# A change to a kernel

A Trainium2 kernel in Tile. Each change is traced through the code before it is run; then its result is given, and at the end why.

## The reference

~~~python
import jax, jax.numpy as jnp
from jax import lax
import numpy as np
D_MODEL = 1024
BATCH = 1
SEQ = 1024
DEPTH = 2
N_MIXERS = 2
N_ATTN_LAYERS = (DEPTH + 1) // 2
N_POOL_LAYERS = DEPTH // 2
GRID_W = 64
EPS = 1e-6
HEAD_DIM = 64
N_HEADS = D_MODEL // HEAD_DIM
N_KV_HEADS = 4
GQA_GROUP = N_HEADS // N_KV_HEADS
Q_BLOCK = 128
ROPE_THETA = 10000.0
ROPE_PAIRS = HEAD_DIM // 4
QKV_DIM = (N_HEADS + 2 * N_KV_HEADS) * HEAD_DIM
POOL_WINDOWS = (2, 4, 8, 16)
N_POOL_GROUPS = len(POOL_WINDOWS)
POOL_GROUP_W = D_MODEL // N_POOL_GROUPS
MEM_LEN = 256
X_HEADS = 4
X_HEAD_DIM = D_MODEL // X_HEADS
D_FF = 2816
CONV_W = 3
kernel_name = "hybrid_axial_gqa_pool_encoder"
def rmsnorm(x, gain):
    x32 = x.astype(jnp.float32)
    y = x32 * lax.rsqrt(jnp.mean(x32 * x32, axis=-1, keepdims=True) + EPS)
    return (y * gain.astype(jnp.float32)).astype(x.dtype)
def axial_rope_tables(seq_len):
    n_rows = seq_len // GRID_W
    row = jnp.repeat(jnp.arange(n_rows, dtype=jnp.float32), GRID_W)
    col = jnp.tile(jnp.arange(GRID_W, dtype=jnp.float32), n_rows)
    inv_freq = ROPE_THETA ** (-jnp.arange(ROPE_PAIRS, dtype=jnp.float32) / ROPE_PAIRS)
    ang = jnp.stack([row[:, None] * inv_freq, col[:, None] * inv_freq], axis=1)
    return jnp.cos(ang), jnp.sin(ang)
def apply_axial_rope(x, cos, sin):
    b, s, h, d = x.shape
    xs = x.astype(jnp.float32).reshape(b, s, h, 2, 2, ROPE_PAIRS)
    x1, x2 = xs[..., 0, :], xs[..., 1, :]
    c = cos[None, :, None]
    sn = sin[None, :, None]
    out = jnp.stack([x1 * c - x2 * sn, x2 * c + x1 * sn], axis=-2)
    return out.reshape(b, s, h, d).astype(x.dtype)
def axial_gqa_attention(h, w_qkv, q_gain, k_gain, w_o):
    b, s, _ = h.shape
    qkv = h @ w_qkv
    q_end = N_HEADS * HEAD_DIM
    k_end = q_end + N_KV_HEADS * HEAD_DIM
    q = qkv[..., :q_end].reshape(b, s, N_HEADS, HEAD_DIM)
    k = qkv[..., q_end:k_end].reshape(b, s, N_KV_HEADS, HEAD_DIM)
    v = qkv[..., k_end:].reshape(b, s, N_KV_HEADS, HEAD_DIM)
    q = rmsnorm(q, q_gain)
    k = rmsnorm(k, k_gain)
    cos, sin = axial_rope_tables(s)
    q = apply_axial_rope(q, cos, sin) * (HEAD_DIM ** -0.5)
    k = apply_axial_rope(k, cos, sin)
    n_blk = s // Q_BLOCK
    qb = q.reshape(b, n_blk, Q_BLOCK, N_KV_HEADS, GQA_GROUP, HEAD_DIM).transpose(1, 0, 3, 4, 2, 5)
    kt = k.transpose(0, 2, 1, 3)
    vt = v.transpose(0, 2, 1, 3)
    def attend_block(q_blk):
        scores = jnp.einsum('bkgqd,bksd->bkgqs', q_blk, kt).astype(jnp.float32)
        p = jax.nn.softmax(scores, axis=-1).astype(vt.dtype)
        return jnp.einsum('bkgqs,bksd->bkgqd', p, vt)
    o = lax.map(attend_block, qb)
    o = o.transpose(1, 0, 4, 2, 3, 5).reshape(b, s, N_HEADS * HEAD_DIM)
    return o @ w_o
def multiscale_pool_mixer(h, w_grp, scale):
    b, s, d = h.shape
    hg = h.astype(jnp.float32).reshape(b, s, N_POOL_GROUPS, POOL_GROUP_W)
    csum = jnp.concatenate(
        [jnp.zeros((b, 1, N_POOL_GROUPS, POOL_GROUP_W), jnp.float32), jnp.cumsum(hg, axis=1)], axis=1)
    t = jnp.arange(s)[:, None]
    win = jnp.array(POOL_WINDOWS, dtype=jnp.int32)[None, :]
    lo = jnp.clip(t - win // 2, 0, s)
    hi = jnp.clip(t + win - win // 2, 0, s)
    s_hi = jnp.take_along_axis(csum, hi[None, :, :, None], axis=1)
    s_lo = jnp.take_along_axis(csum, lo[None, :, :, None], axis=1)
    count = (hi - lo).astype(jnp.float32)[None, :, :, None]
    mixed = (s_hi - s_lo) / count - hg
    y = jnp.einsum('bsgc,gcd->bsgd', mixed, w_grp.astype(jnp.float32)).reshape(b, s, d)
    return (y * scale.astype(jnp.float32)).astype(h.dtype)
def memory_cross_attention(h, mem_n, w_q, w_kv, w_o):
    b, s, _ = h.shape
    m = mem_n.shape[1]
    q = (h @ w_q).reshape(b, s, X_HEADS, X_HEAD_DIM) * (X_HEAD_DIM ** -0.5)
    kv = mem_n @ w_kv
    k = kv[..., :D_MODEL].reshape(b, m, X_HEADS, X_HEAD_DIM)
    v = kv[..., D_MODEL:].reshape(b, m, X_HEADS, X_HEAD_DIM)
    scores = jnp.einsum('bshd,bmhd->bhsm', q, k).astype(jnp.float32)
    p = jax.nn.softmax(scores, axis=-1).astype(v.dtype)
    o = jnp.einsum('bhsm,bmhd->bshd', p, v).reshape(b, s, D_MODEL)
    return o @ w_o
def conv_gated_ffn(h, w_up, conv_w, conv_b, w_down):
    u = h @ w_up
    up = jnp.pad(u, ((0, 0), (1, 1), (0, 0)))
    u = up[:, :-2] * conv_w[0] + up[:, 1:-1] * conv_w[1] + up[:, 2:] * conv_w[2] + conv_b
    gate, val = u[..., :D_FF], u[..., D_FF:]
    return (jax.nn.silu(gate) * val) @ w_down
def setup_inputs(seed: int = 0) -> dict:
    key = jax.random.key(seed)
    ks = jax.random.split(key, 24)
    f32 = jnp.float32
    def nrm(k, shape, scale):
        return jax.random.normal(k, shape, f32) * scale
    def gain(k, shape):
        return 1.0 + 0.05 * jax.random.normal(k, shape, f32)
    na, nb = N_ATTN_LAYERS, N_POOL_LAYERS
    return {
        "x": nrm(ks[0], (BATCH, SEQ, D_MODEL), 1.0),
        "mem": nrm(ks[1], (BATCH, MEM_LEN, D_MODEL), 1.0),
        "attn_norm": gain(ks[2], (na, D_MODEL)),
        "attn_w_qkv": nrm(ks[3], (na, D_MODEL, QKV_DIM), D_MODEL ** -0.5),
        "attn_q_gain": gain(ks[4], (na, HEAD_DIM)),
        "attn_k_gain": gain(ks[5], (na, HEAD_DIM)),
        "attn_w_o": nrm(ks[6], (na, N_HEADS * HEAD_DIM, D_MODEL), (N_HEADS * HEAD_DIM) ** -0.5),
        "pool_norm": gain(ks[7], (nb, D_MODEL)),
        "pool_w": nrm(ks[8], (nb, N_POOL_GROUPS, POOL_GROUP_W, POOL_GROUP_W), POOL_GROUP_W ** -0.5),
        "pool_scale": gain(ks[9], (nb, D_MODEL)),
        "xattn_norm": gain(ks[10], (DEPTH, D_MODEL)),
        "mem_norm": gain(ks[11], (DEPTH, D_MODEL)),
        "xattn_w_q": nrm(ks[12], (DEPTH, D_MODEL, D_MODEL), D_MODEL ** -0.5),
        "xattn_w_kv": nrm(ks[13], (DEPTH, D_MODEL, 2 * D_MODEL), D_MODEL ** -0.5),
        "xattn_w_o": nrm(ks[14], (DEPTH, D_MODEL, D_MODEL), D_MODEL ** -0.5),
        "ffn_norm": gain(ks[15], (DEPTH, D_MODEL)),
        "ffn_w_up": nrm(ks[16], (DEPTH, D_MODEL, 2 * D_FF), D_MODEL ** -0.5),
        "ffn_conv_w": nrm(ks[17], (DEPTH, CONV_W, 2 * D_FF), CONV_W ** -0.5),
        "ffn_conv_b": nrm(ks[18], (DEPTH, 2 * D_FF), 0.02),
        "ffn_w_down": nrm(ks[19], (DEPTH, D_FF, D_MODEL), D_FF ** -0.5),
        "final_norm": gain(ks[20], (D_MODEL,)),
    }
def reference(x, mem, attn_norm, attn_w_qkv, attn_q_gain, attn_k_gain, attn_w_o,
              pool_norm, pool_w, pool_scale,
              xattn_norm, mem_norm, xattn_w_q, xattn_w_kv, xattn_w_o,
              ffn_norm, ffn_w_up, ffn_conv_w, ffn_conv_b, ffn_w_down,
              final_norm):
    ia = 0
    ib = 0
    for i in range(DEPTH):
        if i % N_MIXERS == 0:
            x = x + axial_gqa_attention(rmsnorm(x, attn_norm[ia]), attn_w_qkv[ia],
                                        attn_q_gain[ia], attn_k_gain[ia], attn_w_o[ia])
            ia += 1
        else:
            x = x + multiscale_pool_mixer(rmsnorm(x, pool_norm[ib]), pool_w[ib], pool_scale[ib])
            ib += 1
        x = x + memory_cross_attention(rmsnorm(x, xattn_norm[i]), rmsnorm(mem, mem_norm[i]),
                                       xattn_w_q[i], xattn_w_kv[i], xattn_w_o[i])
        x = x + conv_gated_ffn(rmsnorm(x, ffn_norm[i]), ffn_w_up[i], ffn_conv_w[i],
                               ffn_conv_b[i], ffn_w_down[i])
    return rmsnorm(x, final_norm)
_drawn_inputs = setup_inputs
def setup_inputs(seed=0):
    import zlib
    import numpy as np
    out = dict(_drawn_inputs(seed))
    spreads = {}
    factors = {'attn_norm': 8.0,
     'attn_q_gain': 8.0,
     'attn_k_gain': 8.0,
     'xattn_norm': 7.677,
     'mem_norm': 5.33,
     'ffn_conv_b': 9.59,
     'pool_norm': 3.791,
     'pool_scale': 3.934,
     'ffn_norm': 3.691}
    for name, (base, spread) in spreads.items():
        noise = np.random.default_rng([zlib.crc32(name.encode()), seed]).standard_normal(out[name].shape)
        drawn = base * np.exp(spread * noise) if base else spread * noise
        out[name] = __import__('jax').numpy.asarray(drawn.astype(out[name].dtype))
    for name, factor in factors.items():
        out[name] = (out[name] * factor).astype(out[name].dtype)
    return out
~~~

## The kernel

This version passes the check below. Parts that the changes do not touch are left out, as marked.

~~~python
from contextlib import ExitStack
from functools import partial
import numpy as np
import concourse.bass as bass
import concourse.tile as tile
from concourse import mybir
from concourse.masks import make_identity
F32 = mybir.dt.float32
F32R = mybir.dt.float32r
AF = mybir.ActivationFunctionType
OP = mybir.AluOpType
AX = mybir.AxisListType
P = 128
D = 1024
S = 1024
NT = S // P
# ... lines 17 to 21 left out
NKV = 4
# ... lines 23 to 26 left out
XH = 4
XHD = D // XH
FF = 2816
NF = FF // P
PAD = 8
PIECE = P - 2 * PAD
NPIECE = -(-S // PIECE)
LAST = S - (NPIECE - 1) * PIECE
POOL_ORDER = ((0, "rest"), (2, "stage"), (3, "split"), (5, "norm"), (1, "fetch"), (10, "go"), (6, "split2"),
              (4, "stage2"), (12, "go2"), (4, "out"), (1, "scale"), (2, "mix"), (5, "turn"))
TA, E0, ES, EN = 0, 3, 2, 3
N_SLOTS = 20
def rope_tables():
    rows = S // GRID_W
# ... lines 41 to 45 left out
    cos = np.stack([c, c], axis=2).reshape(S, HD)
    sin = np.stack([-s, s], axis=2).reshape(S, HD)
    return np.ascontiguousarray(np.concatenate([cos, sin], axis=1).astype(np.float32))
def band_table():
    t = np.arange(S)
    parts = []
    for w in WINDOWS:
        lo, hi = np.clip(t - w // 2, 0, S), np.clip(t + w - w // 2, 0, S)
        inside = (t[:, None] >= lo[None, :]) & (t[:, None] < hi[None, :])
        b = inside / (hi - lo)[None, :].astype(np.float64) - np.eye(S)
        first, last = np.zeros((P, PIECE)), np.zeros((P, LAST))
        first[PAD:] = b[:P - PAD, :PIECE]
        last[:LAST + PAD] = b[S - LAST - PAD:, S - LAST:]
        parts += [b[PIECE - PAD:2 * PIECE + PAD, PIECE:2 * PIECE], first, last]
    return np.ascontiguousarray(np.concatenate(parts, axis=1).astype(np.float32))
def skewed(n, *stages):
    for step in range(n + max(lag for lag, _ in stages)):
# ... lines 63 to 65 left out
class Slots:
# ... lines 67 to 72 left out
    def get(self):
        i = min(self.whole(), key=lambda i: max(self.freed[i, 0], self.freed[i, 1]))
        del self.freed[i, 0], self.freed[i, 1]
# ... lines 76 to 78 left out
    def get_half(self):
        h = min(self.freed, key=lambda h: (self.freed[h], (h[0], 1 - h[1]) in self.freed))
        del self.freed[h]
# ... lines 82 to 90 left out
class Seven:
    LO, HI = slice(0, 512), slice(512, 1024)
    def __init__(self, kn, w, columns, X, Xd, gain):
        self.kn, self.nc, self.R = kn, kn.nc, kn.R
        self.w, self.columns, self.X, self.Xd, self.gain = w, columns, X, Xd, gain
        self.H, self.raws, self.ops, self.bank, self.spare, self.ps, self.r = {}, {}, {}, {}, [], {}, {}
    def rows(self, t):
        self.nc.sync.dma_start(out=self.Xd[t * P:(t + 1) * P, :], in_=self.X[t])
        self.r[t] = self.kn.row_rstd(self.X[t])
    def norm(self, t):
        x = self.X[t]
        self.nc.vector.scalar_tensor_tensor(x, x, self.r.pop(t), self.gain, op0=OP.mult, op1=OP.mult)
    def turn(self, t):
        self.ps[t] = [self.kn.psB() for _ in range(2)]
        for b in range(NK):
            self.nc.tensor.transpose(self.ps[t][b // 4][:, b % 4 * P:(b % 4 + 1) * P],
                                     self.X[t][:, b * P:(b + 1) * P], self.kn.ident)
    def parts(self, name, t):
        if name not in self.H:
            self.H[name] = [self.R.get(), self.R.get()]
        return (self.R.v(s, 4)[:, :, t // 2 * P:(t // 2 + 1) * P] for s in self.H[name])
    def keep(self, name, t, src):
        self.kn.hi_lo(*self.parts(name, t), src.rearrange("p (a b) -> p a b", a=4))
    def late(self, name, t):
        lo, hi = self.LO, self.HI
        src = {"T2": self.X[t][:, hi], "T3": self.X[t][:, lo], "T4": self.X[t - 1][:, hi]}[name]
        self.keep(name, t, src)
    def sub(self, e, out, p, q):
        e.tensor_tensor(out=out, in0=p, in1=q, op=OP.subtract)
    def take1(self, t):
        nc, ps, lo, hi = self.nc, self.ps[t], self.LO, self.HI
        x, y = self.X[t - t % 2], self.X[t]
        nc.scalar.copy(y[:, lo], ps[0])
        if t % 2:
            self.sub(nc.vector, x[:, lo], ps[0], x[:, lo])
            self.sub(nc.vector, y[:, hi], ps[1], x[:, lo])
            self.sub(nc.vector, y[:, lo], ps[1], y[:, lo])
    def take2(self, t):
        nc, ps, lo, hi = self.nc, self.ps.pop(t), self.LO, self.HI
        x, y = self.X[t - t % 2], self.X[t]
        if t % 2 == 0:
            nc.scalar.copy(y[:, hi], ps[1])
            self.keep("B11", t, ps[0])
            self.keep("B21", t, ps[1])
        else:
            self.keep("T1", t, x[:, lo])
            self.keep("B22", t, ps[1])
            if t < 4:
                self.fourth(nc.gpsimd, t)
    def fourth(self, e, t):
        x, y, hi = self.X[t - 1], self.X[t], self.HI
        self.sub(e, x[:, hi], x[:, hi], y[:, hi])
    def load(self, f, js=(0, 1)):
        tiles = self.raws.setdefault(f, [])
        more = len(js) if js == (0,) else 4 - len(tiles)
        tiles.extend(self.spare.pop(0) if self.spare else self.kn.scr() for _ in range(more))
        for j in js:
            c = self.columns(f)[j]
            src = self.w[:, c:c + P].rearrange("(k p) n -> p k n", p=P)
            self.nc.sync.dma_start(out=tiles[j].rearrange("p (k n) -> p k n", k=NK), in_=src)
# ... lines 151 to 163 stand in the diff
        for name in names:
            h = self.ops[f, name] = self.R.get_half()
            self.kn.hi_lo(*self.halves(h), self.blocks(f)[name])
    def product(self, f, left, right, out, start):
        R = self.R
        ah, al = (x.rearrange("p (k n) -> p k n", k=4) for x in self.halves(self.ops[f, left]))
        bh, bl = (R.v(s, 4) for s in self.H[right])
        for k in range(4):
            self.kn.mm3(out, ah[:, k], al[:, k], bh[:, k], bl[:, k], start and k == 0, k == 3, not start)
        R.put_half(self.ops.pop((f, left)))
    @staticmethod
    def half(u, h):
        return u.rearrange("p (t h c) -> p h t c", h=2, c=P)[:, h]
    def put(self, u, h, p):
        self.nc.scalar.copy(self.half(u, h), p.rearrange("p (t c) -> p t c", c=P))
    def add(self, u, h, p):
        u = self.half(u, h)
        self.nc.vector.tensor_tensor(out=u, in0=p.rearrange("p (t c) -> p t c", c=P), in1=u, op=OP.add)
    def p2(self, f):
        x = self.kn.psA()[:, :512]
        self.product(f, "A12", "B21", x, True)
        u = self.bank[f] = {"g": self.kn.scr()}
        return lambda: self.put(u["g"], 0, x)
    def p1(self, f):
        u = self.bank[f]
        z = u["z"] = self.kn.psB()
        self.product(f, "A11", "B11", z, True)
        return lambda: self.add(u["g"], 0, z)
    def p5(self, f):
        u = self.bank[f]
        y = u["y"] = self.kn.psB()
        self.product(f, "S1", "T1", y, True)
        u["v"] = self.kn.scr()
        return lambda: self.put(u["v"], 1, y)
    def p6(self, f):
        u = self.bank[f]
        self.product(f, "S2", "T2", u["z"], False)
        return lambda: self.put(u["g"], 1, u["z"])
    def p3(self, f):
        u = self.bank[f]
        self.product(f, "S4", "B22", u["y"], False)
        return lambda: self.add(u["g"], 1, u["y"])
    def p7(self, f):
        u = self.bank[f]
        self.product(f, "S3", "T3", u["z"], False)
        return lambda: self.add(u["v"], 1, u["z"])
    def p4(self, f):
# ... lines 211 to 222 stand in the diff
            gemm(n, t)
            free(n, t)
            u = turns.get(i)
            if u is not None:
                self.turn(u)
            extras.get(i, lambda: None)()
            add(n, t)
            if n:
                self.rows(t)
            if u is not None:
                self.take1(u)
            if n:
                self.norm(t)
            if u is not None:
                self.take2(u)
        dve = self.nc.vector
        read = {2: self.p2(0), 1: self.p1(0)}
        self.turn(t)
        read[2]()
        self.take1(t)
        self.take2(t)
        split(0, "S1")
        read[2], read[0], read[5] = self.p2(1), self.p1(1), self.p5(0)
        read[2]()
        late("T2", t)
        split(0, "S2")
        read[1]()
        late("T2", 5)
        read[6] = self.p6(0)
        split(0, "S4")
        read[0]()
        late("T3", 1)
        late("T3", 3)
        read[5]()
# ... lines 257 to 296 stand in the diff
    def __init__(self, ctx, tc, a, out):
        self.ctx, self.tc, self.nc, self.a, self.out = ctx, tc, tc.nc, a, out
        pool = lambda name, **k: ctx.enter_context(tc.tile_pool(name=name, bufs=1, **k))
        self.cst = pool("cst")
        self.rp = pool("rslots")
        self.fp = pool("fp")
        self.st = pool("st")
        self.R = Slots([self.rp.tile([P, 2048], F32R, name=f"R{i}") for i in range(N_SLOTS)])
        nc = self.nc
        self.ident = self.cst.tile([P, P], F32, name="ident")
        make_identity(nc, self.ident)
        self.mh = self.cst.tile([P, 8], F32, name="mh")
        nc.vector.memset(self.mh, -0.5)
    def psA(self):
        return self.ps.tile([P, 1024], F32, name="pA", bufs=self.banks[0])
    def psB(self):
        return self.ps.tile([P, 512], F32, name="pB", bufs=self.banks[1])
    def psum(self, name, *banks):
        self.banks = banks
        self.ps = self.tc.tile_pool(name=name, bufs=1, space=bass.MemoryType.PSUM, reuse_waits="tile")
        return self.ps
    def scr(self):
        return self.fp.tile([P, 1024], F32, name="scr", bufs=6)
    def stat(self, n, name):
        return self.st.tile([P, n], F32, name=name, bufs=4)
    def hi_lo(self, hi, lo, src, scale=None):
        nc = self.nc
        if scale is None:
            nc.scalar.activation(hi, src, AF.Copy)
            nc.vector.tensor_tensor(out=lo, in0=src, in1=hi.bitcast(F32), op=OP.subtract)
        else:
            nc.scalar.activation(hi, src, AF.Copy, scale=scale)
            nc.vector.scalar_tensor_tensor(lo, src, scale, hi.bitcast(F32), op0=OP.mult, op1=OP.subtract)
    def load_w(self, hi, lo, src, a):
        rv = self.scr().rearrange("p (a b) -> p a b", a=a)
        self.nc.sync.dma_start(out=rv, in_=src)
        self.hi_lo(hi, lo, rv)
    def load_piece(self, w, c0, slots):
        src = w[:, c0:c0 + 256].rearrange("(k p) n -> p k n", p=P)
        h, l = (self.R_(s).rearrange("p (a b) -> p a b", a=8) for s in slots)
        for g in range(2):
            self.load_w(h[:, 4 * g:4 * g + 4], l[:, 4 * g:4 * g + 4], src[:, 4 * g:4 * g + 4, :], 4)
    def stage_piece(self, w, c0, slots, gs=(0, 1)):
        src = w[:, c0:c0 + 256].rearrange("(k p) n -> p k n", p=P)
        h, l = (self.R_(s).rearrange("p (a b) -> p a b", a=8) for s in slots)
        parts = []
        for g in gs:
            raw = self.scr().rearrange("p (a b) -> p a b", a=4)
            self.nc.sync.dma_start(out=raw, in_=src[:, 4 * g:4 * g + 4, :])
            parts.append(lambda raw=raw, g=g: self.hi_lo(h[:, 4 * g:4 * g + 4], l[:, 4 * g:4 * g + 4], raw))
        return parts
    def R_(self, s):
        return self.R.tiles[s] if isinstance(s, int) else s
    def load_rows(self, w, n):
        slots = [self.R.get() for _ in range(4)]
        src = w[:, n * 512:(n + 1) * 512].rearrange("(k p) n -> p k n", p=P)
        for g in range(2):
            h, l = (self.R.v(s, 4) for s in slots[2 * g:2 * g + 2])
            for k in range(2):
# ... lines 356 to 358 left out
    def bcast(self, row):
        t = self.scr()
# ... lines 361 to 363 left out
    def rstd(self, ss, n, width):
# ... lines 365 to 367 left out
        nc.gpsimd.tensor_scalar(ms, ss, 1.0 / width, EPS, op0=OP.mult, op1=OP.add)
        r = self.stat(n, "rs")[:m]
        nc.gpsimd.tensor_tensor(out=r, in0=ms, in1=self.mh[:m, :n], op=OP.pow)
        return r
    def row_rstd(self, x, junk=None):
        ss = self.stat(1, "ss")[:x.shape[0]]
        junk = self.psA() if junk is None else junk
        self.nc.scalar.activation(junk, x, AF.Square, accum_out=ss)
        return self.rstd(ss, 1, D)
    def normed(self, x, gain, dst):
        r = self.row_rstd(x, None if x is dst else dst)
        self.nc.vector.scalar_tensor_tensor(dst, x, r, gain, op0=OP.mult, op1=OP.mult)
# ... lines 380 to 399 left out
    def project(self, w, lhs, X, norm, free, ahead):
        ws = None
        go = []
        for n in range(2):
            ws = self.load_rows(w, n)
            def gemm(t):
# ... lines 406 to 409 left out
                self.nc.vector.tensor_tensor(out=x, in0=p, in1=x, op=OP.add)
                if n:
                    norm[0](t)
                    free(t)
                    if t == NT - 3:
                        go.append(ahead())
# ... lines 416 to 419 left out
            skewed(NT, (0, gemm), *([(1, turn)] if n else []))
            self.R.put(*ws)
    def norm_into(self, X, gain):
        hT, hs = [], {}
        def first(t):
            hs[t] = self.scr()
            self.normed(X[t], gain, hs[t])
        def second(t):
            if t % 4 == 0:
                hT.append([self.R.get() for _ in range(4)])
            self.transposed(hs.pop(t), self.put_T(hT[t // 4], t))
        return (first, second), hT
    def attention(self):
# ... lines 433 to 435 left out
        K = [[R.get() for _ in range(2)] for _ in range(2)]
        V = [R.get() for _ in range(2)]
        units = [(j, hh, i) for j in range(NT // 2) for hh in range(NH) for i in range(2)]
        Q, prs, OT, sums = {}, {}, [], {}
        def scores(u):
# ... lines 441 to 453 left out
            nc.vector.tensor_reduce(nm, s, axis=AX.X, op=OP.max, negate=True)
            pr = prs[u] = self.scr()
            rs = self.stat(1, "sum")
            nc.scalar.activation(pr, s, AF.Exp, bias=nm, accum_out=rs)
            ri = self.stat(1, "inv")
            nc.vector.reciprocal(ri, rs)
            nc.gpsimd.tensor_scalar(pr, pr, ri, 1.0, op0=OP.mult, op1=OP.mult)
# ... lines 461 to 463 left out
        with tc.tile_pool(name="qk", bufs=1, reuse_waits="tile") as qk, self.psum("psq", 1, 6) as self.ps:
# ... lines 465 to 468 left out
            def tables():
# ... lines 470 to 476 left out
                nc.gpsimd.tensor_scalar(gq, gq, HD ** -0.5, 1.0, op0=OP.mult, op1=OP.mult)
                tk = self.scr().rearrange("p (t i c) -> p t i c", t=NT, i=2)
                for dst, g in ((tk, gk), (tab, gq)):
                    nc.gpsimd.tensor_tensor(out=dst[:, :, 0], in0=tab[:, :, 0],
                                            in1=g[:, None, :].to_broadcast([P, NT, HD]), op=OP.mult)
                    d6, t6 = (x[:, :, 1].rearrange("p t (x i c) -> p t x i c", x=2, i=2) for x in (dst, tab))
                    g4 = g.rearrange("p (x i c) -> p x i c", x=2, i=2)
                    for x in range(2):
                        for i in range(2):
                            nc.gpsimd.tensor_tensor(out=d6[:, :, x, i], in0=t6[:, :, x, i],
                                                    in1=g4[:, None, x, 1 - i].to_broadcast([P, NT, ROPE_PAIRS]),
                                                    op=OP.mult)
                tabs["k"], tabs["q"] = tk, tab
            hT = [[R.get() for _ in range(4)] for _ in range(2)]
# ... lines 491 to 497 left out
            def head_rstd(p):
# ... lines 499 to 501 left out
                nc.vector.tensor_reduce(ss, sq.rearrange("p (h c) -> p h c", h=4), axis=AX.X, op=OP.add)
                return self.rstd(ss, 4, HD)
            def roped(p, r, tab, t):
                qn = qk.tile([P, 256], F32, name="qn", bufs=2)
                q3 = qn.rearrange("p (h c) -> p h c", h=4)
                nc.vector.tensor_tensor(out=q3, in0=p.rearrange("p (h c) -> p h c", h=4),
                                        in1=r[:, :, None].to_broadcast([P, 4, HD]), op=OP.mult)
# ... lines 509 to 512 left out
                for i in range(2):
                    nc.vector.tensor_tensor(out=b5[:, :, :, i, :], in0=q5[:, :, :, 1 - i, :],
                                            in1=s5[:, None, :, i, :].to_broadcast([P, 4, 2, ROPE_PAIRS]), op=OP.mult)
                nc.vector.tensor_tensor(out=q3, in0=q3, in1=tab[:, t, 0][:, None, :].to_broadcast([P, 4, HD]), op=OP.mult)
                nc.gpsimd.tensor_tensor(out=qn, in0=qn, in1=b, op=OP.add)
                return q3
            def split_k(kr, half):
                kst = R.hv(half)[:, :768].rearrange("p (h i c) -> p h i c", h=4, i=3)
                nc.scalar.activation(kst[:, :, 0:3:2], kr[:, :, None, :].to_broadcast([P, 4, 2, HD]), AF.Copy)
                nc.vector.tensor_tensor(out=kst[:, :, 1], in0=kr, in1=kst[:, :, 0].bitcast(F32), op=OP.subtract)
# ... lines 523 to 541 left out
            order = [(half, g) for half in range(2) for g in range(NKV)]
            items = [None] * NT + [(half, g, t) for half, g in order for t in range(4 * half, 4 * half + 4)]
            hs, ps, rs, turned = {}, {}, {}, {}
            kst = [R.get_half() for _ in range(2)]
            def load(i):
                hs[i] = self.scr()
                nc.sync.dma_start(out=hs[i], in_=xin[i * P:(i + 1) * P, :])
# ... lines 549 to 551 left out
            def turn_h(i):
                if i < NT:
                    self.transposed(hs.pop(i), self.put_T(hT[i // 4], i))
            def gemm(i):
# ... lines 556 to 570 left out
                if t % 4 == 3:
                    if ws is w0:
# ... lines 573 to 575 left out
            def rope(i):
                t = i if i < NT else items[i][2]
                turned[i] = roped(ps.pop(i)[:, :256], rs.pop(i), tabs["k" if i < NT else "q"], t)
            def split(i):
                turned[i] = split_k(turned[i], kst[i % 2]) if i < NT else split_q(turned[i])
            def turn(i):
                if i < NT:
                    turn_k(turned.pop(i), i)
                    if i == NT - 1:
                        R.put_half(*kst)
                else:
                    half, g, t = items[i]
                    turn_q(turned.pop(i), t, Q[g, half])
            def piece(n):
                sets[order[n]] = w0 if n == 0 else wk if n % 2 else wv
                return self.stage_piece(w, order[n][1] * 256, sets[order[n]])
            def step(i):
                for lag, stage in ((3, split), (2, rope)):
# ... lines 594 to 596 left out
                if 0 <= n < len(order):
                    if i % 4 == 3:
                        parts.append(piece(n))
                    elif i % 4 != 0:
                        parts[n][i % 4 - 1]()
                if 0 <= i < NT - 3:
                    load(i + 3)
# ... lines 604 to 606 left out
                if 0 <= i < len(items):
                    gemm(i)
# ... lines 609 to 613 left out
            with tc.manual_schedule():
                load(0)
# ... lines 616 to 619 left out
                load(1)
# ... lines 621 to 626 left out
                load(2)
# ... lines 628 to 633 left out
        with tc.tile_pool(name="at", bufs=1, reuse_waits="tile") as at:
# ... lines 635 to 637 left out
            def turn_p(u):
                ph, pl = parts(u)
                c = slice(u % 2 * P, (u % 2 + 1) * P)
                self.transposed(prs.pop(u), lambda g, p: self.hi_lo(ph[:, 4 * g:4 * g + 4, c], pl[:, 4 * g:4 * g + 4, c], p))
            def values(u):
# ... lines 643 to 654 left out
                if hh % 2 == 0:
                    sums[0] = at.tile([P, 256], F32, name="osum", bufs=2)
                oo = sums[0][(hh % 2) * HD:(hh % 2 + 1) * HD]
                nc.scalar.copy(oo, o[HD:])
                nc.vector.tensor_tensor(out=oo, in0=o[:HD], in1=oo, op=OP.add)
                if hh % 2:
                    hi, lo = (R.v(x, 8)[:, hh // 2] for x in OT[j])
                    nc.gpsimd.tensor_scalar(hi, sums[0], 1.0, 1.0, op0=OP.mult, op1=OP.mult)
                    nc.gpsimd.tensor_tensor(out=lo, in0=sums[0], in1=hi.bitcast(F32), op=OP.subtract)
# ... lines 664 to 669 left out
    def memory_T(self, i):
# ... lines 671 to 673 left out
        for t in range(MEM // P):
            h = self.scr()
# ... lines 676 to 725 left out
    def cross(self, i, hT, qT, ws):
# ... lines 727 to 744 left out
        def scores(t):
# ... lines 746 to 754 left out
            nc.vector.tensor_reduce(nm, s, axis=AX.X, op=OP.max, negate=True)
            pr = prs[t] = self.scr()
            p3 = pr.rearrange("p (h m) -> p h m", h=XH)
            rs = self.stat(4, "sum4")
            for h in range(XH):
                nc.scalar.activation(p3[:, h], s[:, h], AF.Exp, bias=nm[:, h:h + 1], accum_out=rs[:, h:h + 1])
            ri = self.stat(4, "inv4")
            nc.vector.reciprocal(ri, rs)
            for h in range(XH):
                nc.gpsimd.tensor_scalar(p3[:, h], p3[:, h], ri[:, h:h + 1], 1.0, op0=OP.mult, op1=OP.mult)
            if t % 4 == 3:
                R.put(*(qT[h, half] for h in range(XH)))
        def turn(t):
            if t < 2:
                PT[t] = [R.get() for _ in range(4)]
            self.transposed(prs.pop(t), self.put_T(PT[t % 2], t // 2))
        def values(half, ms):
            pt = PT[half]
            if not ms[0]:
                O.append([R.get() for _ in range(4)])
# ... lines 775 to 777 left out
                cols = slice(m * P, (m + 1) * P)
                for k in range(2):
                    bh, bl = self.blk(pt, (m // 2) * 2 + k, slice(0, 512))
                    self.mm3(p, vh[:, k, cols], vl[:, k, cols], bh, bl, k == 0, k == 1)
                h, l = self.blk(o, m, slice(0, 512))
                self.hi_lo(h, l, p)
            if ms[-1] == NK - 1:
                R.put(*pt)
        for t in range(4):
            scores(2 * t)
            memory_part(4 + t)
        for t in range(4):
            scores(2 * t + 1)
            turn(2 * t)
        values(0, (0, 1))
        turn(1)
        values(0, (2, 3))
        turn(3)
        turn(5)
        values(0, (4, 5))
        turn(7)
        values(0, (6, 7))
        values(1, range(NK))
        R.put(*kT, *v)
        return O
    def conv_table(self, i):
        nc, a = self.nc, self.a
        cw = self.scr()
        c3 = cw[:2 * NF, :512].rearrange("p (j c) -> p j c", j=4)
        nc.sync.dma_start(out=c3[:, :3], in_=a["ffn_conv_w"][i].rearrange("j (f c) -> f j c", c=P))
        nc.sync.dma_start(out=c3[:, 3], in_=a["ffn_conv_b"][i].rearrange("(f c) -> f c", c=P))
        def turn():
            cp = self.psB()[:, :4 * 2 * NF].rearrange("p (j f) -> p j f", j=4)
            for j in range(4):
                nc.tensor.transpose(cp[:, j, :], c3[:, j, :], self.ident[:2 * NF, :2 * NF])
            self.cv = self.cst.tile([P, 4, 2 * NF], F32, name="conv")
            nc.vector.tensor_copy(self.cv, cp)
        return turn
    def ffn(self, i, w, lhs, X, free, late):
        nc, R, a = self.nc, self.R, self.a
        Xd = self.tc.dram_tile([S, D], F32, name=f"Xd{i}")
        U = Seven(self, a["ffn_w_up"][i], lambda f: (f * P, (NF + f) * P), X, Xd, self.bcast(a["ffn_norm"][i]))
        def gemm(n, t):
            ps[t] = self.psB()
            for k in range(NK):
                self.mm3(ps[t], *lhs(t, k), *self.blk(ws[n], k, slice(0, 512)), k == 0, k == NK - 1)
        def add(n, t):
            x = X[t][:, n * 512:(n + 1) * 512]
            nc.vector.tensor_tensor(out=x, in0=ps.pop(t), in1=x, op=OP.add)
        def freed(n, t):
            if t == NT - 1:
                R.put(*ws[n])
            if n:
                free(t)
        ps = {}
        ws = [self.load_rows(w, n) for n in range(2)]
        return self.ffn_main(i, U, X, Xd, late, partial(U.begin, gemm, add, freed, self.conv_table(i)))
    def ffn_main(self, i, U, X, Xd, late, begin):
        nc, R = self.nc, self.R
# ... lines 837 to 862 stand in the diff
            raw = self.scr()
            nc.sync.dma_start(out=raw, in_=(G if kind == "g" else wd)[f * P:(f + 1) * P, :])
# ... lines 865 to 906 stand in the diff
        for t in range(NT):
            X[t] = free[t]
            nc.sync.dma_start(out=X[t], in_=Xd[t * P:(t + 1) * P, :])
        while first:
            operand(*first.pop(0))
        def down(t, fs):
            for n in range(2):
                p = self.psB()
                for k, f in enumerate(fs):
                    gh, gl = (R.hv(h)[:, t * P:(t + 1) * P] for h in hl["g", f])
                    dh, dl = (R.hv(h)[:, n * 512:(n + 1) * 512] for h in hl["d", f])
                    self.mm3(p, gh, gl, dh, dl, k == 0, k == len(fs) - 1)
                x = X[t][:, n * 512:(n + 1) * 512]
                nc.vector.tensor_tensor(out=x, in0=p, in1=x, op=OP.add)
        def free_round(fs):
            for f in fs:
                for kind in "gd":
                    R.put_half(*hl.pop((kind, f)))
        for r, fs in enumerate(rounds[:-1]):
            nxt = [(kind, f) for f in rounds[r + 1] for kind in ("g", "d")]
            if r == len(rounds) - 2:
                late()
            for t in range(NT):
                if nxt:
                    operand(*nxt.pop(0))
                down(t, fs)
            free_round(fs)
        return lambda t: down(t, rounds[-1]), lambda: free_round(rounds[-1])
    def pool_weights(self):
        nc, R, a = self.nc, self.R, self.a
        g8 = self.scr()
        nc.sync.dma_start(out=g8[:NK, :P], in_=a["pool_norm"][0].rearrange("(k p) -> k p", p=P))
        gp = self.psB()[:, :NK]
        nc.tensor.transpose(gp, g8[:NK, :P], self.ident[:NK, :NK])
        gain = self.st.tile([P, NK], F32, name="pgain")
        nc.vector.tensor_copy(gain, gp)
        sc = self.bcast(a["pool_scale"][0]).rearrange("p (g c) -> p g c", g=4)
        wp = [R.get(), R.get()]
        wsrc = a["pool_w"][0].rearrange("g (k p) c -> p (g k) c", p=P)
        for g in range(2):
            raw = self.scr()
            nc.sync.dma_start(out=raw.rearrange("p (b c) -> p b c", b=4), in_=wsrc[:, 4 * g:4 * g + 4, :])
            r4 = raw.rearrange("p (g k c) -> p g k c", g=2, k=2)
            for b in range(4):
                nc.vector.scalar_tensor_tensor(r4[:, b // 2, b % 2], r4[:, b // 2, b % 2], gain[:, 4 * g + b:4 * g + b + 1],
                                               sc[:, 2 * g + b // 2], op0=OP.mult, op1=OP.mult)
            self.hi_lo(R.tiles[wp[0]][:, g * 1024:(g + 1) * 1024], R.tiles[wp[1]][:, g * 1024:(g + 1) * 1024], raw)
        band = self.scr()
        nc.sync.dma_start(out=band[:, :4 * (2 * PIECE + LAST)], in_=a["band"])
        return wp, band
    def pool_mixer(self, X, wp, band, before, done, ready):
        nc, R, a = self.nc, self.R, self.a
        wh, wl = (R.v(s, 8) for s in wp)
        band = band[:, :4 * (2 * PIECE + LAST)].rearrange("p (w c) -> p w c", w=4)
        norm, hT = self.norm_into(X, self.bcast(a["xattn_norm"][1]))
        Y, mT = {}, {}
        def fetch(j):
            y = Y[j] = self.scr()
            n0, n1 = j * PIECE - PAD, min(j * PIECE + PIECE + PAD, S)
# ... lines 966 to 972 left out
        def scale(j):
# ... lines 974 to 977 left out
            nc.scalar.activation(y, y, AF.Copy, scale=rs)
        def mix(j):
            p = self.psA().rearrange("p (c n) -> p c n", c=NK)
            c0, n = {0: (PIECE, PIECE), NPIECE - 1: (2 * PIECE, LAST)}.get(j, (0, PIECE))
            y = Y.pop(j)[:rows(j)]
# ... lines 983 to 991 left out
        def out(t):
            p = self.psA()
            m = mT.pop(t)
# ... lines 995 to 999 left out
            nc.vector.tensor_tensor(out=X[t], in0=p, in1=X[t], op=OP.add)
            R.put_half(*m)
        ws, parts = [], {}
        def load(g):
            if not g:
                ws.extend((R.get(), R.get()))
            parts[g], = self.stage_piece(a["xattn_w_q"][1], 0, ws, (g,))
# ... lines 1007 to 1010 left out
        def rest(t):
            before(t)
            if t == NT - 1:
                done()
        stages = {"rest": rest, "fetch": fetch, "scale": scale, "mix": mix, "out": out, "norm": norm[0], "turn": norm[1],
                  "stage": lambda t: t == 0 and load(0), "split": lambda t: t == 0 and parts[0](),
                  "stage2": lambda t: t == 0 and load(1), "split2": lambda t: t == 0 and parts[1](),
                  "go": lambda t: t == 0 and go(0), "go2": lambda t: t == 0 and go(1)}
        with self.tc.manual_schedule():
            for step in range(NT + 8):
                for lag, stage in POOL_ORDER:
                    t = step - lag
                    if stage in ("fetch", "scale", "mix"):
# ... lines 1024 to 1027 left out
                    for j in js:
                        if 0 <= j < (NPIECE if stage in ("fetch", "scale", "mix") else NT):
# ... lines 1030 to 1032 left out
    def run(self):
        nc, R, a = self.nc, self.R, self.a
        OT = self.attention()
        xp = self.ctx.enter_context(self.tc.tile_pool(name="xres", bufs=1, reuse_waits="tile"))
        X = [xp.tile([P, D], F32, name=f"X{t}") for t in range(NT)]
# ... lines 1038 to 1041 left out
        def free(t):
# ... lines 1043 to 1049 left out
        self.project(a["attn_w_o"][0], lhs, X, norm, free, lambda: cross_ahead(0, hT))
        for i in range(2):
# ... lines 1052 to 1054 left out
            def free(t):
                if t >= NT - 2:
                    R.put(*O[t % 2])
            def late():
                if i == 0:
                    ready["pool"] = self.pool_weights()
            rest, done = self.ffn(i, a["xattn_w_o"][i], lhs, X, free, late)
            if i == 0:
                hT = self.pool_mixer(X, *ready["pool"], rest, done, ready)
            else:
                gain = self.bcast(a["final_norm"])
                def last(t):
                    h = self.scr()
                    r = self.row_rstd(X[t], h)
                    n = 2 if t == NT - 1 else 1
                    for g in range(n):
                        c = slice(g * D // n, (g + 1) * D // n)
                        nc.vector.scalar_tensor_tensor(h[:, c], X[t][:, c], r, gain[:, c], op0=OP.mult, op1=OP.mult)
# ... lines 1073 to 1077 left out
def build(shapes):
# ... lines 1079 to 1081 left out
    out = nc.dram_tensor("out_0", (1, S, D), F32, kind="ExternalOutput").ap()
# ... lines 1083 to 1094 left out
~~~

## The check

Each version is built for the chip and then run in the instruction-level simulator with its race detector on. The run must end, and the outputs must be finite and agree with the reference within bounds. A version can fail by a data race, a semaphore race, a deadlock, NaN or inf, wrong values, a read of memory that it has not written, or a refusal by the build. The simulator fills memory that was never written with NaN and refuses most reads of bytes that still belong to an earlier tile. Tile gives a tile its slot at its first write; tiles of one tag take their slots in the order in which the code first writes them, while other ready work may be reordered; a deadlock over slots is found when the kernel is built.

## Change 1, to the kernel above

~~~diff
--- before.py
+++ after.py
@@ -151,13 +151,13 @@
     def blocks(self, f):
         names = (("A11", "A12"), ("A21", "A22"), ("S1", "S2"), ("S3", "S4"))
         return {n: r[:, h * 512:(h + 1) * 512] for r, pair in zip(self.raws[f], names) for h, n in enumerate(pair)}
-    def sums(self, f, which=("S1", "S2", "S4", "S3"), e=None):
+    def sums(self, f, *which):
         b = self.blocks(f)
         how = {"S1": ("A21", "A22", OP.add), "S2": ("S1", "A11", OP.subtract), "S4": ("A12", "S2", OP.subtract),
                "S3": ("A11", "A21", OP.subtract)}
         for n in which:
             p, q, op = how[n]
-            (e or self.nc.gpsimd).tensor_tensor(out=b[n], in0=b[p], in1=b[q], op=op)
+            self.nc.vector.tensor_tensor(out=b[n], in0=b[p], in1=b[q], op=op)
     def halves(self, h):
         return self.R.hv(h)[:, :512], self.R.hv(h)[:, 512:]
     def split(self, f, *names):
@@ -211,12 +211,12 @@
         u = self.bank[f]
         self.product(f, "A22", "T4", u["z"], False)
         return lambda: self.put(u["v"], 0, u["z"])
-    def begin(self, gemm, add, free, between, gate, value):
+    def begin(self, gemm, add, free, between, gate):
         late, split = self.late, self.split
         steps = ((0, 0), (0, 2), (1, 0), (1, 2), (0, 4), (1, 4), (0, 6), (1, 6),
                  (0, 1), (1, 1), (0, 3), (1, 3), (0, 5), (0, 7), (1, 5), (1, 7))
         turns = {3: 0, 4: 2, 6: 4, 8: 6, 10: 1, 12: 3, 15: 5}
-        extras = {1: between, 2: lambda: self.load(0), 6: lambda: self.load(1, (0,)), 7: lambda: self.sums(0),
+        extras = {1: between, 2: lambda: self.load(0), 6: lambda: self.load(1, (0,)), 7: lambda: self.sums(0, "S1", "S2", "S4", "S3"),
                   14: lambda: (split(0, "A12", "A11"), late("T2", 1), late("T2", 3)),
                   15: lambda: split(1, "A12", "A11")}
         for i, (n, t) in enumerate(steps):
@@ -257,40 +257,33 @@
         read[3] = self.p3(0)
         late("T3", 5)
         late("T3", 7)
-        read[6]()
         split(0, "S3")
         self.fourth(dve, 5)
         self.fourth(dve, 7)
         self.spare.extend(self.X[j] for j in (1, 3, 5))
         self.load(1, (1,))
+        late("T4", 1)
+        read[6]()
         read[7] = self.p7(0)
-        late("T4", 1)
-        late("T4", 3)
-        read[3]()
-        late("T4", 5)
-        late("T4", 7)
+        for j in (3, 5, 7):
+            late("T4", j)
+        split(0, "A22")
         self.spare.extend(self.X[j] for j in (7, 0, 2, 4, 6))
         self.load(2)
-        split(0, "A22")
         read[7]()
+        read[3]()
         read[4] = self.p4(0)
-        self.sums(1, ("S1",), dve)
+        self.sums(1, "S1")
         split(1, "S1")
+        read[5] = self.p5(1)
+        self.sums(1, "S2")
+        split(1, "S2")
+        read[4]()
+        del self.raws[0]
         gate[0]()
-        self.sums(1, ("S2",), dve)
-        split(1, "S2")
-        read[5] = self.p5(1)
-        read[4]()
-        self.sums(1, ("S4", "S3"), dve)
+        self.sums(1, "S4", "S3")
         split(1, "S4")
-        gate[1]()
         read[5]()
-        value[0]()
-        split(1, "S3", "A22")
-        value[1]()
-        self.sums(2)
-        del self.raws[0]
-        self.done(1)
     def done(self, f):
         self.spare.extend(self.raws.pop(f)[1 if f == 1 else 0:])
 class Kernel:
@@ -837,26 +830,29 @@
         wd = self.a["ffn_w_down"][i]
         G = self.tc.dram_tile([FF, S], F32, name=f"G{i}")
         C = {}
-        def conv1(u, f):
-            c = C[f] = self.scr()
-            nc.scalar.activation(c, u, AF.Identity, scale=self.cv[:, 1, f:f + 1], bias=self.cv[:, 3, f:f + 1])
-            nc.vector.scalar_tensor_tensor(c[:, 1:], u[:, :S - 1], self.cv[:, 0, f:f + 1], c[:, 1:],
-                                           op0=OP.mult, op1=OP.add)
-        def conv2(u, f):
-            c = C[f]
-            nc.vector.scalar_tensor_tensor(c[:, :S - 1], u[:, 1:], self.cv[:, 2, f:f + 1], c[:, :S - 1],
-                                           op0=OP.mult, op1=OP.add)
-        def gate(f):
-            def finish():
-                conv2(U.bank[f]["g"], f)
-                nc.scalar.activation(C[f], C[f], AF.Silu)
-            return lambda: conv1(U.bank[f]["g"], f), finish
-        def value(f):
-            def finish():
-                c = C.pop(NF + f)
-                nc.vector.tensor_tensor(out=c, in0=c, in1=C.pop(f), op=OP.mult)
-                nc.sync.dma_start(out=G[f * P:(f + 1) * P, :], in_=c)
-            return (lambda: conv1(U.bank[f]["v"], NF + f), lambda: conv2(U.bank.pop(f)["v"], NF + f), finish)
+        def taps(name, j):
+            def centre(f):
+                u, c = U.bank[f][name], self.scr()
+                C[name, f] = c
+                nc.scalar.activation(c, u, AF.Identity, scale=self.cv[:, 1, j + f:j + f + 1],
+                                     bias=self.cv[:, 3, j + f:j + f + 1])
+            def left(f):
+                u, c = U.bank[f][name], C[name, f]
+                nc.vector.scalar_tensor_tensor(c[:, 1:], u[:, :S - 1], self.cv[:, 0, j + f:j + f + 1], c[:, 1:],
+                                               op0=OP.mult, op1=OP.add)
+            def right(f):
+                u, c = U.bank[f].pop(name), C[name, f]
+                nc.vector.scalar_tensor_tensor(c[:, :S - 1], u[:, 1:], self.cv[:, 2, j + f:j + f + 1], c[:, :S - 1],
+                                               op0=OP.mult, op1=OP.add)
+            return centre, left, right
+        G0, G1, G2 = taps("g", 0)
+        V0, V1, V2 = taps("v", NF)
+        def silu(f):
+            nc.scalar.activation(C["g", f], C["g", f], AF.Silu)
+        def gated(f):
+            c = C.pop(("v", f))
+            nc.vector.tensor_tensor(out=c, in0=c, in1=C.pop(("g", f)), op=OP.mult)
+            nc.sync.dma_start(out=G[f * P:(f + 1) * P, :], in_=c)
         rounds = [list(range(f, min(f + 4, NF))) for f in range(0, NF, 4)]
         hl = {}
         def operand(kind, f):
@@ -865,42 +861,46 @@
             hs = hl[kind, f] = [R.get_half(), R.get_half()]
             self.hi_lo(R.hv(hs[0]), R.hv(hs[1]), raw)
         first = [(kind, f) for f in rounds[0] for kind in ("g", "d")]
-        order = ("A12", "A11", "S1", "S2", "S4", "S3", "A22")
-        def pair(f):
-            left = list(order)
-            nothing = lambda: None
-            def ahead(n=1):
-                for _ in range(n):
-                    if f + 1 < NF:
-                        if left:
-                            U.split(f + 1, left.pop(0))
-                            if not left:
-                                U.done(f + 1)
-                    elif first:
-                        operand(*first.pop(0))
-            g, v, before = gate(f), value(f), value(f - 1)
-            todo = ((U.p1, before[1] if f > 1 else nothing), (U.p5, before[2]), (U.p6, nothing), (U.p3, g[0]),
-                    (U.p7, g[1]), (lambda f: U.p2(f + 1) if f + 1 < NF else nothing, nothing), (U.p4, v[0]))
-            for j, (product, then) in enumerate(todo):
-                if f > 1 or j > 1:
-                    product(f)()
-                if f + 2 < NF:
-                    if j == 0:
-                        U.load(f + 2)
-                    elif j == 5:
-                        U.sums(f + 2, ("S1", "S2"))
-                    elif j == 6:
-                        U.sums(f + 2, ("S4", "S3"))
-                ahead((1, 1, 2, 0, 1, 1, 1)[j] if 1 < f < NF - 1 else (0, 0, 1, 0, 2, 2, 2)[j] if f == 1 else j != 5)
-                then()
+        A12, A11, S1, S2, S4, S3, A22 = "A12", "A11", "S1", "S2", "S4", "S3", "A22"
+        p2 = lambda f: U.p2(f + 1)
+        def sums(n, *names):
+            return lambda f: f + n < NF and U.sums(f + n, *names)
+        def split(*names):
+            return lambda f: f + 1 < NF and U.split(f + 1, *names)
+        def ahead(f):
             if f == NF - 1:
-                v[1]()
-                v[2]()
+                operand(*first.pop(0))
+        def load(f):
+            if f + 2 < NF:
+                U.load(f + 2)
+        def done(f):
+            if f + 1 < NF:
+                U.done(f + 1)
+        def back(what):
+            return lambda f: what(f - 1)
+        steady = ((U.p1, load, back(V1), split(A12), ahead), (U.p5, back(V2), split(A11), ahead),
+                  (U.p6, back(gated), split(S1), ahead), (U.p3, G0, split(S2), sums(1, S4, S3), ahead),
+                  (U.p7, G1, split(S4), ahead), (p2, G2, split(S3), silu),
+                  (U.p4, V0, split(A22), done, sums(2, S1, S2), ahead))
+        second = ((U.p6, lambda f: U.split(f, S3, A22), lambda f: U.done(f), back(G1)),
+                  (U.p3, back(G2), back(silu), back(V0), lambda f: U.sums(f + 1, S1, S2), split(A12)),
+                  (U.p7, back(V1), G0, split(A11)), (p2, load, back(V2), lambda f: U.sums(f + 1, S4, S3), split(S1)),
+                  (U.p4, G1, split(S2), back(gated), G2, silu, V0, split(S4, S3, A22), done, sums(2, S1, S2)))
+        def pair(f, todo):
+            for product, *then in todo:
+                read = product(f) if product is not p2 or f + 1 < NF else lambda: None
+                read()
+                for what in then:
+                    what(f)
         with self.tc.manual_schedule():
-            begin(gate(0), value(0))
-            for f in range(1, NF - 1):
-                pair(f)
-        pair(NF - 1)
+            begin((lambda: G0(0),))
+            pair(1, second)
+            for f in range(2, NF - 1):
+                pair(f, steady)
+        pair(NF - 1, steady)
+        V1(NF - 1)
+        V2(NF - 1)
+        gated(NF - 1)
         for s in U.H.values():
             R.put(*s)
         free = list(U.spare)
~~~

### Trace

1. Hunks in order.
 - `sums`: names become varargs; the engine is always `nc.vector`; it writes halves of raw tiles 2 and 3.
 - `begin`: drops `value`; `extras[7]` names all four sums.
 - Tail of `begin`: moves `read[6]()`, the `late("T4", ..)` calls, `split(0, "A22")`, `read[3]()`, `p5(1)` and `read[4]()`. It keeps only `gate[0]`, and drops `split(1, "S3", "A22")`, `sums(2)` and `done(1)`.
 - `ffn_main`: `taps` gives centre, left and right for gate and value, with new `scr` tiles in `C`.
 - The pair loop becomes the tables `second` and `steady`, touching `scr` (6 slots), psB, psA, R halves and X tiles.

2. Are all callers consistent? `begin((lambda: G0(0),))` fills `gate` behind the partial's four arguments. `self.sums(1, "S1")` and `U.sums(f + n, *names)` fit the varargs. `back(V1)` calls `V1(f - 1)`. `p2` is compared by identity, so the last pair skips it. Names resolve.

3. Are the vector sums legal? All operands are 128-partition SBUF tiles starting at partition 0, in one quadrant, so the hang condition the Trainium skill gives for two SBUF inputs in different quadrants does not arise. S2 reads S1, S4 reads S2, and each call order keeps that: for f=1 S1, S2, then S4 and S3; for f=2 S1 and S2 at p3, S4 and S3 at the p2 entry.

4. Accumulator z of f=0: `p1` is read by `read[1]`, then p6 adds. `read[6]()` must precede the p7 product, and it stands directly before `read[7] = self.p7(0)`. `read[7]()` precedes `self.p4(0)`. Accumulator y: `read[5]()` stands before `self.p3(0)`; `read[3]()` comes later and adds into g half 1, which `read[6]` had put. `G0(0)` comes after both. Values stay the same sums.

5. PSUM count: at `p5(1)` the live psB tiles are z0, z1 and y1, since y0 ended with `read[3]()`. The earlier peak z0, z1, y0 was also three. No growth.

6. X tiles: `spare` receives X1, X3, X5 after `fourth(dve, 5)`, `fourth(dve, 7)` and T3. T4 reads X0, X2, X4, X6, and all four reads stand before these join `spare`. `load(2)` pops X7, X0, X2, X4, leaving X6. In pair 1 `done(1)` adds X1, X3, X5, so `load(3)` finds four. `done(2)` returns four for `load(4)`. The list never runs short.

7. R slots: seven operands in `H` take 14 of 20, leaving 12 halves. Getting T4's two slots before p7 holds only S3's half extra. In the last pair, six halves are held before p1. Each of six `ahead` calls adds two while one is released: 7, 8, 9, 10, 11, 12. That just fits.

8. Operand presence: `begin` leaves S2 and S4 of f=1; `split(f, S3, A22)` comes after p6, before p7 and p4. For f=2 the second table splits A12 and A11, then S1, then S2, S4, S3, A22. Pair 2 starts with p1 on A11, and p2(2) has consumed A12. Good.

9. `scr` slots in `begin`. Live before `G0(0)`: raw tile 0 of f=1, g0, g1, v0, because the four raw tiles of f=0 had their last reads at the splits. `G0(0)` makes five. `sums(1, "S4", "S3")` is the last read of the raw tile, leaving four, and `read[5]()` writes v1: g0, v0, g1, v1, Cg0, five in all.

10. `scr` slots in pair 1.
 - p6 entry: `G1(0)`, still 5.
 - p3 entry: `G2(0)` ends g0 (4); `V0(0)` first writes Cv0 (5).
 - p7 entry: `G0(1)` first writes Cg1 (6). Live: v0, g1, v1, Cg0, Cv0, Cg1.
 - p2 entry: `read()` runs before the rest of the tuple. It is `self.put(u["g"], 0, x)`, the first write of g2, a seventh tile in a tag with `bufs=6`.

11. Can any of the six be finished by then? v0 ends at `back(V2)`, which stands after `read()` in the same tuple. g1 ends at `G2(1)` and v1 at `V2(1)`, later still. Cg0 and Cv0 end at `back(gated)`, in the p4 entry. Cg1 ends later. None is released earlier in the written order. The block is inside `tc.manual_schedule()`, so if written order is kept as a whole, g2's first write waits for a release placed behind it.

12. Could another engine pass the blocked write? The put is on ACT and `V2(0)` is on the vector engine. V2(0) needs v0 and Cv0 after `V1(0)`, nothing from g2. If the manual order is kept per engine only, V2(0) runs ahead and v0's slot goes to g2, after which the peak is 6. No printed line settles which holds.

13. Was this pressure there before? The replaced code ran `before[2]` after p5 of pair 1, ending Cg0 and Cv0 before `g[0]` wrote Cg1, so it never passed six in written order. The `steady` table peaks at five: v(f-1), Cg, Cv, g(f), then v(f). Only `second` reaches seven.

14. Last pair: `silu` and `V0` run in the skipped-p2 and p4 entries, then `V1`, `V2`, `gated` for 21. Each `C` key is made before its pop, and `bank[f].pop("v")` follows the p4 put. Clean.

15. Weighing: values, PSUM, X tiles and R halves close. The open place is g2's first write in pair 1, with six `scr` tiles live and every release written later under a manual schedule. If that schedule is strict, the build finds a slot deadlock; if only engine order binds, `V2(0)` closes it and the version should pass. The forecast leans to the deadlock.

Verdict before the run: it deadlocks (chance of passing: 42 in 100).

### Result

The version passed the check. It also gave the right result on a Trainium2 chip.

## Why change 1 passed

A near version gave wrong values:

~~~text
output 0 (1, 1024, 1024): relative error 7.761e-01 (under 2e-2 is asked for); farthest at (0, 431, 725): -2.5434682369232178 for 2.57790470123291
~~~

From that version to this one:

~~~diff
--- before.py
+++ after.py
@@ -864,6 +864,6 @@
         A12, A11, S1, S2, S4, S3, A22 = "A12", "A11", "S1", "S2", "S4", "S3", "A22"
         p2 = lambda f: U.p2(f + 1)
-        def sums(*names):
-            return lambda f: f + 2 < NF and U.sums(f + 2, *names)
+        def sums(n, *names):
+            return lambda f: f + n < NF and U.sums(f + n, *names)
         def split(*names):
             return lambda f: f + 1 < NF and U.split(f + 1, *names)
@@ -880,11 +880,11 @@
             return lambda f: what(f - 1)
         steady = ((U.p1, load, back(V1), split(A12), ahead), (U.p5, back(V2), split(A11), ahead),
-                  (U.p6, back(gated), split(S1), ahead), (U.p3, G0, split(S2), sums(S4, S3), ahead),
+                  (U.p6, back(gated), split(S1), ahead), (U.p3, G0, split(S2), sums(1, S4, S3), ahead),
                   (U.p7, G1, split(S4), ahead), (p2, G2, split(S3), silu),
-                  (U.p4, V0, split(A22), done, sums(S1, S2), ahead))
+                  (U.p4, V0, split(A22), done, sums(2, S1, S2), ahead))
         second = ((U.p6, lambda f: U.split(f, S3, A22), lambda f: U.done(f), back(G1)),
                   (U.p3, back(G2), back(silu), back(V0), lambda f: U.sums(f + 1, S1, S2), split(A12)),
                   (U.p7, back(V1), G0, split(A11)), (p2, load, back(V2), lambda f: U.sums(f + 1, S4, S3), split(S1)),
-                  (U.p4, G1, split(S2), back(gated), G2, silu, V0, split(S4, S3, A22), done, sums(S1, S2)))
+                  (U.p4, G1, split(S2), back(gated), G2, silu, V0, split(S4, S3, A22), done, sums(2, S1, S2)))
         def pair(f, todo):
             for product, *then in todo:
~~~

The riskiest place is the operand sums, because `sums` writes each result into a half of the raw tiles and `"S4": ("A12", "S2", OP.subtract)` needs S2 already written. In `steady`, pair f forms S1 and S2 of f+2 after p4, and the next pair's p3 entry runs `sums(1, S4, S3)` on that same index. `split(S4)` follows in the p7 entry. For f=3, pair 1 supplies S1 and S2 through `sums(2, S1, S2)`, and pair 2 supplies S4 and S3.

The near version had offset 2 in both places. Pair 2 then formed S4 and S3 of f=4, so f=3 never got either. From f=4 on, S4 was taken from the S2 half before S1 and S2 were formed, three entries later in the same pair. `load` fills only `tiles[j] for j in js`, the first two raw tiles. The others hold finite leftovers in tiles recycled through `spare`. No tile change marks those bytes as foreign, which likely explains relative error 7.761e-01 rather than a refused read. The deciding rule comes from the code: S1, S2, then S4, for one index.

The seven `scr` tiles also resolve. The put of g2 can wait on ACT for v0's slot while `V2` runs on the vector engine, and V2(0) needs nothing from g2.

The trace in hindsight. Step 11 counted correctly: in pair 1, g2 is a seventh `scr` tile and `back(V2)` is written after `read()`. The error is in step 15, which let `tc.manual_schedule()` count as one strict order across all engines. Nothing printed said that, and the verdict rested on it. Step 12 had already found the escape: `right` reads v0 and its own `C` tile, both ready after `V1(0)`, on a different engine from the put. A cycle would need V2(0) to be held behind g2's first write, by data or by the vector engine's written order, and neither holds it. The pass shows that this written order builds.

Step 3 claimed that each call order keeps S1, S2, S4, but traced only f=1 and f=2. Step 8 also stopped at f=2. The steady trips, from f=3, were never followed through `sums(1, S4, S3)` and `sums(2, S1, S2)`, exactly where the near version broke.

To carry over. When chained partial sums are moved into a software-pipelined table with index offsets, list for the first steady index and a middle one which trip forms each sum and which reads it. When more tiles of a tag are live in written order than `bufs`, call it a deadlock only after finding what holds the release behind the blocked write: a data dependency, or a fixed order such as an engine's written order under a manual schedule.
